# A change to a kernel

A Trainium2 kernel in raw Bass. Each change is traced through the code before it is run; then its result is given, and at the end why.

## The inputs

From the reference program:

~~~python
D_MODEL = 1024
BATCH = 1
SEQ = 512
DEPTH = 2
N_EVEN = (DEPTH + 1) // 2
N_ODD = DEPTH // 2
A_HEADS = 8
A_HEAD_DIM = 64
IDX_HEADS = 4
IDX_DIM = 64
TOPK_MAX = 256
Q_BLOCK = 128
B_HEADS = 4
B_DK = 64
B_DV = 128
GLA_RANK = 16
GLA_TAU = 16.0
GLA_CHUNK = 64
C_WIDTH = D_MODEL
CONV_WIDTH = 31
REL_BUCKETS = 32
REL_MAX_EXACT = 16
REL_MAX_DIST = 128
EPS = 1e-6
A_W = A_HEADS * A_HEAD_DIM
B_KW = B_HEADS * B_DK
B_VW = B_HEADS * B_DV
EVEN_SPLIT = [A_W, A_W, A_W, A_W,
              IDX_HEADS * IDX_DIM, IDX_DIM, IDX_HEADS,
              B_KW, B_KW, B_VW, B_VW, GLA_RANK]
EVEN_COLS = int(sum(EVEN_SPLIT))
ODD_SPLIT = [C_WIDTH, C_WIDTH, C_WIDTH]
ODD_COLS = int(sum(ODD_SPLIT))
MIX_W = A_W + B_VW
kernel_name = "hybrid_dsa_gla_conformer_block"
_drawn_inputs = setup_inputs
def setup_inputs(seed: int = 0) -> dict:
    key = jax.random.key(seed)
    ks = jax.random.split(key, 20)
    f32 = jnp.float32
    nrm = lambda k, shape, s: jax.random.normal(k, shape, f32) * s
    return {
        "x": nrm(ks[0], (BATCH, SEQ, D_MODEL), 1.0),
        "rel_bias": nrm(ks[1], (REL_BUCKETS, A_HEADS), 0.5),
        "norm_even": 1.0 + nrm(ks[2], (N_EVEN, D_MODEL), 0.02),
        "w_in_even": nrm(ks[3], (N_EVEN, D_MODEL, EVEN_COLS), D_MODEL ** -0.5),
        "w_gla_lr": nrm(ks[4], (N_EVEN, GLA_RANK, B_KW), GLA_RANK ** -0.5),
        "b_gla_lr": nrm(ks[5], (N_EVEN, B_KW), 0.1),
        "gla_norm": 1.0 + nrm(ks[6], (N_EVEN, B_DV), 0.02),
        "w_out_even": nrm(ks[7], (N_EVEN, MIX_W, D_MODEL), MIX_W ** -0.5),
        "norm_odd": 1.0 + nrm(ks[8], (N_ODD, D_MODEL), 0.02),
        "w_in_odd": nrm(ks[9], (N_ODD, D_MODEL, ODD_COLS), D_MODEL ** -0.5),
        "conv_w": nrm(ks[10], (N_ODD, CONV_WIDTH, C_WIDTH), CONV_WIDTH ** -0.5),
        "conv_b": nrm(ks[11], (N_ODD, C_WIDTH), 0.02),
        "conv_ln_g": 1.0 + nrm(ks[12], (N_ODD, C_WIDTH), 0.02),
        "conv_ln_b": nrm(ks[13], (N_ODD, C_WIDTH), 0.02),
        "w_out_odd": nrm(ks[14], (N_ODD, C_WIDTH, D_MODEL), C_WIDTH ** -0.5),
        "norm_f": 1.0 + nrm(ks[15], (D_MODEL,), 0.02),
    }
def setup_inputs(seed=0):
    import zlib
    import numpy as np
    out = dict(_drawn_inputs(seed))
    spreads = {}
    factors = {'norm_even': 2.949,
     'b_gla_lr': 2.97,
     'gla_norm': 6.568,
     'norm_odd': 6.336,
     'conv_b': 4.409,
     'conv_ln_g': 7.643,
     'conv_ln_b': 8.0,
     'norm_f': 2.864}
    for name, (base, spread) in spreads.items():
        noise = np.random.default_rng([zlib.crc32(name.encode()), seed]).standard_normal(out[name].shape)
        drawn = base * np.exp(spread * noise) if base else spread * noise
        out[name] = __import__('jax').numpy.asarray(drawn.astype(out[name].dtype))
    for name, factor in factors.items():
        out[name] = (out[name] * factor).astype(out[name].dtype)
    return out
~~~

## The kernel

This version passes the check below. Parts that the changes do not touch are left out, as marked.

~~~python
from contextlib import ExitStack
import concourse.bass as bass
from concourse import mybir
F32 = mybir.dt.float32
F32R = mybir.dt.float32r
BF16 = mybir.dt.bfloat16
I32 = mybir.dt.int32
U8 = mybir.dt.uint8
ALU = mybir.AluOpType
ACT = mybir.ActivationFunctionType
AX = mybir.AxisListType
P = 128
D = 1024
S = 512
KC = D // P
TB = S // P
HALF = S // 2
EPS = 1e-6
AH, AD = 8, 64
IH, ID = 4, 64
# ... lines 21 to 37 left out
C_QB = C_WI + IH
C_KB = C_QB + BH * DK
C_VB = C_KB + BH * DK
# ... lines 41 to 47 stand in the diff
    for d in range(S):
        if d < MAXEX:
            b = d
# ... lines 51 to 54 left out
def plan_slots():
    a = lambda m, c: ("a", (0,), [(0, m, c, 256)])
    b = lambda m, c, ks: [("b", ks[0:4], [(0, m, c, 512)]), ("b", ks[4:8], [(0, m, c, 512)])]
    up = tuple(range(KC))
    s = [("a", (0,), [(0, "e", C_QI, P), (P, "e", C_QI + P, P)]),
         ("a", (0,), [(0, "e", C_KI, ID + IH), (ID + IH, "e", C_LR, RANK)]),
         a("e", C_QB), a("e", C_KB)]
# ... lines 62 to 68 stand in the diff
    s += b("oo", 0, up) + b("oo", 512, up)
    return s
def hybrid_trunk(nc, x, rel_bias, norm_even, w_in_even, w_gla_lr, b_gla_lr, gla_norm, w_out_even,
                 norm_odd, w_in_odd, conv_w, conv_b, conv_ln_g, conv_ln_b, w_out_odd, norm_f, out):
# ... lines 73 to 81 stand in the diff
            if S_ODD <= j < S_OO:
                c0 = pieces[0][2]
                if c0 < D:
                    CHUNK[j] = c0 // P
                    evac_by += ["val", "act"]
                else:
                    GATE[j] = (c0 - 2 * D) // P
# ... lines 89 to 100 stand in the diff
        raw_full[j] = n_in[j % 2]
    ctx = ExitStack()
# ... lines 103 to 108 stand in the diff
        w_hi = [sb(f"w_hi{i}", [P, 2048], F32R) for i in range(3)]
        w_lo = [sb(f"w_lo{i}", [P, 2048], F32R) for i in range(3)]
        hT_hi = sb("hT_hi", [P, KC, S], F32R)
        hT_lo = sb("hT_lo", [P, KC, S], F32R)
        r_x = sb("r_x", [P, 4096])
        r_oa = sb("r_oa", [P, 2048])
# ... lines 115 to 124 stand in the diff
        ident_bf = sb("ident_bf", [P, P], BF16)
        ones = sb("ones", [P, P])
        level_mask = sb("level_mask", [P, 6, P], U8)
        NROW = CW + 4
        pvec = sb("pvec", [P, KC, NROW])
        pb3 = sb("pb3", [P, 4])
# ... lines 131 to 138 left out
        stat = sb("stat", [P, 16])
        half_sq = sb("half_sq", [P, 2 * TB])
# ... lines 141 to 153 left out
        x_t = r_x[:].rearrange("p (t d) -> p t d", t=TB)
# ... lines 155 to 195 left out
        prod = [r_g[:, 512 * i:512 * i + 512] for i in range(4)]
        pool_acc = [r_g[:, 2048 + 512 * i:2560 + 512 * i] for i in range(4)]
        quad_diag = [[r_vb[:, 1024 + P * (2 * i + a):1024 + P * (2 * i + a + 1)] for a in range(2)] for i in range(2)]
        u_rows = [t[:].rearrange("p (g t) -> p g t", g=4) for t in (r_att, r_ka)]
        ln_sq = [(r_qkb if c < 4 else r_va)[:, 512 * (c % 4):512 * (c % 4) + 512] for c in range(KC)]
# ... lines 201 to 206 stand in the diff
            last = bias_tab[:, h, w - 1:w]
            return bass.AP(last.tensor, last.offset, [list(last.ap[0]), [-1, w]])
        def cols_k(t, c0, c1):
            return t[:].rearrange("p (k n) -> p k n", k=KC)[:, :, c0:c1]
        def hx(tb, c):
            return (oa if c < 4 else ob)[:, tb, P * (c % 4):P * (c % 4) + P]
        bias_rows = nc.dram_tensor("bias_rows", [AH, S + P], F32, kind="Internal").ap()
        bank = [ctx.enter_context(nc.psum_tensor(f"bank{i}", [P, 512], F32)) for i in range(8)]
# ... lines 215 to 219 left out
        lr_zero = sem("lr_zero")
        raw_in = [sem(f"raw_in{i}") for i in range(2)]
# ... lines 222 to 227 stand in the diff
        pool_chain = sem("pool_chain")
        first_raw = sem("first_raw")
# ... lines 230 to 232 left out
        hi_ready = sem("hi_ready")
        lo_ready = sem("lo_ready")
        squares = sem("squares")
        half_squares = sem("half_squares")
        var_ready = sem("var_ready")
# ... lines 238 to 243 left out
        hT_in_bank = sem("hT_in_bank")
        hT_hi_ready = sem("hT_hi_ready")
        hT_ready = sem("hT_ready")
        half_used = sem("half_used")
        group_done = sem("group_done")
        act_emptied = sem("act_emptied")
        dve_emptied = sem("dve_emptied")
# ... lines 251 to 272 left out
        ob_summed = sem("ob_summed")
# ... lines 274 to 276 left out
        qk_done = sem("qk_done")
# ... lines 278 to 284 left out
        oa_emptied = sem("oa_emptied")
# ... lines 286 to 309 left out
        mixed_a = sem("mixed_a")
# ... lines 311 to 329 left out
        NSTEP = TB * AH
        ATT_S0 = S_GB
# ... lines 332 to 341 stand in the diff
            b = (4 + (FIRST[S_ODD] + c // 2) % 4) if half == 0 else c // 2
            return bank[b][:, HALF * (c % 2):HALF * (c % 2) + HALF]
# ... lines 344 to 351 stand in the diff
            return QUAD_CHUNKS.index(c) + 1
        block = ctx.enter_context(nc.Block())
        @block.sync
        def _(sp):
            x_rows = x[0].rearrange("(t p) d -> t p d", p=P)
            for t in (0, 1):
                sp.dma_start(x_t[:, t, :], x_rows[t]).then_inc(x_in[t], 16)
            sp.dma_start(even_rows[:], norm_even.rearrange("a (c p) -> (a c) p", p=P)).then_inc(even_in, 16)
            raw_0 = w_raw[0][:].rearrange("p (k n) -> p k n", k=KC)
            src_0 = WSRC["e"].rearrange("(k p) n -> p k n", p=P)[:, :, C_QI:C_QI + 2 * P]
            sp.dma_start(raw_0[:, 0:4, :], src_0[:, 0:4, :]).then_inc(first_raw, 16)
            sp.dma_start(raw_0[:, 4:KC, :], src_0[:, 4:KC, :]).then_inc(raw_in[0], 16)
            for t in (2, 3):
# ... lines 365 to 370 stand in the diff
                    if kind == "a":
                        dst = w_raw[j % 2][:].rearrange("p (k n) -> p k n", k=KC)[:, :, at:at + n]
                        src = WSRC[m].rearrange("(k p) n -> p k n", p=P)[:, :, c0:c0 + n]
# ... lines 374 to 376 left out
                    sp.dma_start(dst, src).then_inc(raw_in[j % 2], 16)
# ... lines 378 to 392 left out
            for j in range(3, NS):
                if j == 4:
                    sp.wait_ge(ki_ready, 1)
                    sp.dma_start(kiT[ID:2 * ID, :], kiT[0:ID, :]).then_inc(ki_twice, 16)
                if j == 5:
                    sp.wait_ge(rev_ready, 1)
                    sp.dma_start(bias_rows, bias_by_dist).then_inc(bias_stored, 16)
                if j in TABLE_HEADS:
                    sp.wait_ge(bias_stored, 16)
                    sp.wait_ge(normed, 2 * TB)
                    h0, h1 = TABLE_HEADS[j]
# ... lines 404 to 410 stand in the diff
                    sp.wait_ge(quad_rows_ready, 1)
                    for g in range(4):
                        for q in range(4):
                            sp.dma_start(quad_w[32 * q:32 * q + 32, g, :, :],
                                         quad_rows[32 * g:32 * g + 32, q, :, :]).then_inc(quad_w_in, 16)
                c = j - S_ODD - 4
                if c in QUAD_CHUNKS:
                    sp.wait_ge(u_ready, c + 1)
# ... lines 419 to 430 left out
            for t in range(TB):
                for half in range(2):
                    cols = slice(512 * half, 512 * half + 512)
# ... lines 434 to 437 left out
        def _(pool):
            chain = [0]
            def link(ins):
                chain[0] += 1
                ins.then_inc(pool_chain, 1)
                pool.wait_ge(pool_chain, chain[0])
# ... lines 444 to 459 left out
            def rsqrt(first, last, ready, value, done):
                pool.wait_ge(ready, value)
                nc.gpsimd.tensor_tensor(rstd[:, first:last], stat[:, first:last], minus_half[:, first:last],
                                        ALU.pow).then_inc(done, 1)
            def split_lo(j):
                pool.wait_ge(hi_ready, j)
                if j >= 3:
                    wait_slot_used(pool, j - 3)
                if j == 1:
# ... lines 469 to 475 stand in the diff
                if i == 0:
                    pool.wait_ge(hi_ready, j)
                    wait_slot_used(pool, j - 3)
                ins = nc.gpsimd.tensor_tensor(w_lo[j % 3][:, cols], w_raw[j % 2][:, cols],
                                              w_hi[j % 3][:, cols].bitcast(F32), ALU.subtract)
                if i == 3:
                    ins.then_inc(lo_ready, 1)
# ... lines 483 to 512 left out
            def diff(it):
# ... lines 514 to 518 left out
                if it == "k":
                    dv = dst.rearrange("p (b c) -> p b c", c=P)
                    bv = bsum.rearrange("p (b c) -> p b c", c=P)
                    last = bv[:, :, P - 1:P].to_broadcast([P, 8, P])
# ... lines 523 to 530 left out
            def add_products(c):
                for k in range(1, POOL_TAPS):
# ... lines 533 to 536 left out
                    nc.gpsimd.tensor_tensor(pool_acc[c % 4], pool_acc[c % 4], prod[m % 4], ALU.add).then_inc(pool_added, 1)
            def add_outputs():
                for i, (dst, a, b, c) in enumerate(((0, 0, 1, 2), (1, 2, 3, 4), (2, 4, 5, 6))):
                    pool.wait_ge(conv_done, c)
                    nc.gpsimd.tensor_tensor(prod[dst], conv_y(a), conv_y(b), ALU.add).then_inc(y_added, 1)
                    if i == 1:
                        pool.wait_ge(y_added, 2)
                        nc.gpsimd.tensor_tensor(prod[0], prod[0], prod[1], ALU.add).then_inc(y_added, 1)
# ... lines 545 to 551 stand in the diff
                    for i in range(3):
                        pool.wait_ge(lnsq_ready, 2 * i + 2)
                        nc.gpsimd.tensor_tensor(ln_sq[2 * i], ln_sq[2 * i], ln_sq[2 * i + 1],
                                                ALU.add).then_inc(lnsq_paired, 1)
# ... lines 556 to 589 left out
        def _(act):
            chain = [0]
            def link(ins):
                chain[0] += 1
# ... lines 594 to 612 stand in the diff
                    nc.scalar.activation(hT_hi[:, c, HALF * half:HALF * half + HALF], half_bank(half, c), ACT.Copy,
                                         scale=scale(c)).then_inc(hT_hi_ready, 1)
            def empty(g, dst, rows=P, scale=1.0, func=ACT.Copy):
                act.wait_ge(group_done, g + 1)
                nc.scalar.activation(dst, proj_bank(g)[0:rows, :], func, scale=scale).then_inc(act_emptied, 1)
            def row_square(t, buf):
                act.wait_ge(x_in[t], 16)
                nc.scalar.activation(buf, x_t[:, t, :], ACT.Square, accum_out=stat[:, t:t + 1]).then_inc(squares, 1)
# ... lines 621 to 642 left out
            def soft(n):
# ... lines 644 to 647 left out
                nc.scalar.activation(prob[n % 2][:, 0:w], logit[n % 2][:, 0:w], ACT.Exp, bias=neg_max[:, n:n + 1],
                                     accum_out=row_sum[:, n:n + 1]).then_inc(prob_ready, 1)
            for s_ in range(S_OE):
# ... lines 651 to 660 left out
                elif s_ == 2:
                    empty(g, qbT[:, 0:S], scale=DK ** -0.5)
                    act.wait_ge(wi_T, 1)
                    nc.scalar.activation(wi[:], bank[6][:, 0:TB * (RANK + IH)].rearrange(
                        "p (t c) -> p t c", t=TB)[:, :, 0:IH], ACT.Copy,
                        scale=ID ** -0.5 * IH ** -0.5).then_inc(wi_ready, 1)
# ... lines 667 to 693 left out
                elif S_QA <= s_ < S_VA:
                    its = ITEM_STEP.get(s_ + 1, [])
                    c = 2 * (s_ - S_QA) if s_ < S_KA else 2 * (s_ - S_KA)
                    if s_ == S_QA:
# ... lines 698 to 700 left out
                        for q in range(4):
                            rows = slice(32 * q, 32 * q + 32)
# ... lines 703 to 722 left out
                elif s_ >= ATT_S0:
# ... lines 724 to 734 left out
                    if s_ == S_GB + 1:
                        act.wait_ge(act_emptied, evacs_through(FIRST[S_GB] + 3, "act"))
                        nc.scalar.activation(r_vb[:], r_vb[:], ACT.Silu).then_inc(gates_silu, 1)
# ... lines 738 to 745 stand in the diff
                    n = TB * half + t
                    if n0 + n:
                        act.wait_ge(half_squares, n0 + n)
# ... lines 749 to 765 stand in the diff
                act.wait_ge(u_ready, c + 1)
                for k in range(POOL_TAPS):
                    tap, m = PE_TAPS + k, (POOL_TAPS - 1) * c + k - 1
                    src, w = upad[c % NPAD][:, tap:tap + S], pvec[:, c, tap:tap + 1]
# ... lines 770 to 781 left out
            for s_ in range(S_ODD, S_OO):
                split_hi(s_ + 2)
                g = FIRST[s_]
                if s_ in CHUNK:
# ... lines 786 to 790 left out
                    for a in range(N_QUADS[c]):
                        for q in range(4):
                            nc.scalar.activation(quad_diag[c % 2][a][:, 32 * q:32 * q + 32], ident_4[:], ACT.Copy,
                                                 scale=quad_w[:, q, a, c:c + 1]).then_inc(diag_ready, 1)
# ... lines 795 to 822 left out
            for c in range(KC):
# ... lines 824 to 827 left out
                else:
                    wait_slot_used(act, S_OO - 1)
# ... lines 830 to 832 left out
            for s_ in range(S_OO, NS - 2):
                split_hi(s_ + 2)
            def final_left(t):
                act.wait_ge(rstd_ready, 2 * TB + t + 1)
# ... lines 837 to 844 stand in the diff
            chain = [0]
            def link(ins):
                chain[0] += 1
                ins.then_inc(dve_chain, 1)
                dve.wait_ge(dve_chain, chain[0])
            def scale_rows(t, count):
                dve.wait_ge(rstd_ready, count)
                nc.vector.tensor_scalar(oa[:, t, :], x_t[:, t, 0:512], rstd[:, t:t + 1], None,
                                        ALU.mult).then_inc(normed, 1)
                nc.vector.tensor_scalar(ob[:, t, :], x_t[:, t, 512:], rstd[:, t:t + 1], None,
                                        ALU.mult).then_inc(normed, 1)
            def row_variance(t, n0, half):
                dve.wait_ge(half_squares, n0 + TB * half + t + 1)
                v = stat[:, t:t + 1]
                if half == 0:
                    link(nc.vector.tensor_scalar(v, half_sq[:, t:t + 1], 1.0 / D, EPS, ALU.mult, ALU.add))
# ... lines 861 to 872 stand in the diff
                    cols = slice(HALF * half, HALF * half + HALF)
                    nc.vector.scalar_tensor_tensor(
                        out=hT_lo[:, c, cols], in0=half_bank(half, c), scalar=scale(c),
                        in1=hT_hi[:, c, cols].bitcast(F32), op0=ALU.mult, op1=ALU.subtract).then_inc(hT_ready, 1)
# ... lines 877 to 910 left out
            for b in range(NB):
                lo_d, hi_d = starts[b], starts[b + 1]
                last = nc.vector.tensor_copy(bias_by_dist[:, P + lo_d:P + hi_d],
# ... lines 914 to 961 left out
            EARLY_ROUNDS = ROUNDS - 8
# ... lines 963 to 1092 left out
            dve.wait_ge(oa_emptied, TB - 1)
            nc.vector.tensor_tensor(oa[:, 0:TB - 1, :], oa[:, 0:TB - 1, :], gate_a[:, 0:TB - 1, :],
                                    ALU.mult).then_inc(mixed_a, 1)
            empty_oa(TB - 1)
            dve.wait_ge(oa_emptied, TB)
# ... lines 1098 to 1104 stand in the diff
                        g = FIRST[s0 + 2 * half] + t
                        dve.wait_ge(group_done, g + 1)
                        xs = x_t[:, t, 512 * half:512 * half + 512]
                        nc.vector.tensor_tensor(xs, proj_bank(g)[:], xs, ALU.add).then_inc(dve_emptied, 1)
# ... lines 1109 to 1111 left out
                        if half:
                            if t == 0:
                                for u in range(TB):
# ... lines 1115 to 1146 stand in the diff
                ins = nc.vector.memset(upad[i][:, 0:CW - 1], 0.0)
            link(ins)
            chunk_slots = sorted(CHUNK, key=lambda j: CHUNK[j])
            def glu(c):
                g = FIRST[chunk_slots[c]]
                dve.wait_ge(act_emptied, evacs_through(g + 1, "act"))
# ... lines 1153 to 1254 left out
                    norm_scale(c + 2)
            m_low(KC - 1)
# ... lines 1257 to 1263 stand in the diff
                dve.wait_ge(rstd_ready, 2 * TB + t + 1)
                dve.wait_ge(weighted, TB + t + 1)
                nc.vector.tensor_scalar(x_t[:, t, 512:], x_weighted[:, t, 512:], rstd[:, t:t + 1], None,
                                        ALU.mult).then_inc(y_right, 1)
            residual(S_OO, lambda t, half: row_variance(t, 2 * TB, half), final_rows, weigh)
# ... lines 1269 to 1282 stand in the diff
            def even_rows_in(t):
                half = t // 2
                if half:
                    pe.wait_ge(even_ready, 1)
                    pe.wait_ge(hT_ready, 4)
# ... lines 1288 to 1320 left out
            def slot_ready(j):
                pe.wait_ge(lo_ready, j + 1)
            def group_a(j, i, between={}, signal={}):
# ... lines 1324 to 1326 left out
                wh = w_hi[j % 3][:].rearrange("p (k n) -> p k n", k=KC)
                wl = w_lo[j % 3][:].rearrange("p (k n) -> p k n", k=KC)
                passes = ((wh, hT_hi), (wh, hT_lo), (wl, hT_hi))
                order = [(k, q) for k in range(KC) for q in range(3)]
# ... lines 1331 to 1337 left out
                        ins.then_inc(signal[n + 1], 1)
                ins.then_inc(group_done, 1)
# ... lines 1340 to 1346 stand in the diff
                wl = w_lo[j % 3][:].rearrange("p (k n) -> p k n", k=4)
                for i in range(*part):
                    k = ks[i]
                    if hT_base is not None:
                        pe.wait_ge(hT_ready, hT_base + (i if first else 4 + i) + 1)
                    for q, (h, w) in enumerate(((hT_hi, wh), (hT_hi, wl), (hT_lo, wh))):
                        ins = nc.tensor.matmul(proj_bank(g)[:], h[:, k, P * t:P * t + P], w[:, i, :],
                                               start=(first and i == 0 and q == 0), stop=(final and i == 3 and q == 2))
                if part[1] == 4:
                    if final:
                        ins.then_inc(group_done, 1)
                    elif t == TB - 1:
                        ins.then_inc(half_used, 1)
            def first_products(half, ks, q, begins=False, ends=False):
                wh = w_hi[0][:].rearrange("p (k n) -> p k n", k=KC)
                wl = w_lo[0][:].rearrange("p (k n) -> p k n", k=KC)
# ... lines 1363 to 1531 left out
            for s_ in range(3, S_OE):
# ... lines 1533 to 1544 left out
                else:
                    for t in range(TB):
                        for half in range(2):
# ... lines 1548 to 1550 left out
                            unit_b(s_, t, part=(2 * half, 2 * half + 2))
                            if n <= 0:
                                qk_pair(2 * n + 2)
                            if n >= 0:
# ... lines 1555 to 1583 stand in the diff
                    bank_free(g)
                cols = slice(HALF * half, HALF * half + HALF)
                wh = w_hi[S_ODD % 3][:].rearrange("p (k n) -> p k n", k=KC)
                wl = w_lo[S_ODD % 3][:].rearrange("p (k n) -> p k n", k=KC)
# ... lines 1588 to 1688 left out
    for i, (shape, dtype) in enumerate(_OUTS):
# ... lines 1690 to 1694 left out
~~~

## The check

Each version is built for the chip and then run in the instruction-level simulator with its race detector on. The run must end, and the outputs must be finite and agree with the reference within bounds. A version can fail by a data race, a semaphore race, a deadlock, NaN or inf, wrong values, a read of memory that it has not written, or a refusal by the build. The simulator fills memory that was never written with NaN and refuses most reads of bytes that still belong to an earlier tile.

## Change 1, to the kernel above

~~~diff
--- before.py
+++ after.py
@@ -41,7 +41,7 @@
 C_GB = C_VB + BH * DV
 C_LR = C_GB + BH * DV
 M_KI = ID + RANK + IH
-B_FIRST = (4, 5, 6, 7, 0, 1, 2, 3)
+MIX = ("late b", "late a", "s1", "s2", "s3", "early a", "s4")
 def bucket_starts():
     import math
     first = {}
@@ -62,7 +62,7 @@
     s += b("e", C_VB, up)
     s += [a("e", C_QA), a("e", C_QA + 256), a("e", C_KA), a("e", C_KA + 256)]
     s += b("e", C_VA, up) + b("e", C_GB, up) + b("e", C_GA, up)
-    s += b("oe", 0, B_FIRST) + b("oe", 512, B_FIRST)
+    s += [("s", up[4:8], [(0, "oe", 0, 512)]), ("s", up[0:4], [(0, "oe", 0, 512)])] + [("t", (), [])] * (len(MIX) - 2)
     vg = lambda c: ("a", (0,), [(0, "o", c * P, P), (P, "o", D + c * P, P)])
     gate = lambda n: a("o", 2 * D + n * 256)
     s += [vg(c) for c in range(KC)] + [gate(n) for n in range(4)]
@@ -73,9 +73,10 @@
     SLOTS = plan_slots()
     NS = len(SLOTS)
     WSRC = {"e": w_in_even[0], "oe": w_out_even[0], "o": w_in_odd[0], "oo": w_out_odd[0]}
-    S_VB, S_QA, S_KA, S_VA, S_GB, S_GA, S_OE, S_ODD, S_OO = 4, 6, 8, 10, 12, 14, 16, 20, 32
+    S_VB, S_QA, S_KA, S_VA, S_GB, S_GA, S_OE, S_ODD, S_OO = 4, 6, 8, 10, 12, 14, 16, 23, 35
     FIRST, evac_by = {}, []
     CHUNK, GATE = {}, {}
+    BEGINS = [j for j, slot in enumerate(SLOTS) if slot[0] == "b" and (j < S_OE) == (j % 2 == 0)]
     for j, (kind, ks, pieces) in enumerate(SLOTS):
         if kind == "a":
             FIRST[j] = len(evac_by)
@@ -89,12 +90,12 @@
                     evac_by += ["act", "act"]
             else:
                 evac_by += ["act"] if j == 1 else ["act", "act"]
-        elif j % 2 == 0:
+        elif j in BEGINS:
             FIRST[j] = FIRST[j + 1] = len(evac_by)
             evac_by += ["residual" if j >= S_OE else "act"] * TB
     def evacs_through(g, who):
         return sum(1 for e in evac_by[:g + 1] if e == who)
-    R_MIX, R_ODD, R_OUT = 2 * KC, 3 * KC, 5 * KC
+    R_ODD, R_OUT = 2 * KC, 4 * KC
     raw_full, n_in = {}, [0, 0]
     for j, (_, ks, pieces) in enumerate(SLOTS):
         n_in[j % 2] += 16 * len(pieces) if j else 16
@@ -103,6 +104,10 @@
     with ctx:
         def sb(name, shape, dt=F32):
             return ctx.enter_context(nc.sbuf_tensor(name, shape, dt))
+        def shared(name, shape):
+            with nc.sbuf_tensor(name, shape, F32) as plain:
+                pass
+            return plain, sb(name + "_split", shape, F32R)
         def sem(name):
             return ctx.enter_context(nc.semaphore(name))
         w_raw = [sb(f"w_raw{i}", [P, 2048]) for i in range(2)]
@@ -115,10 +120,10 @@
         r_ob = sb("r_ob", [P, 2048])
         r_qa = sb("r_qa", [P, 2048])
         r_ka = sb("r_ka", [P, 4 * (S + 4)])
-        r_va = sb("r_va", [P, 2048])
+        r_va, r_va_split = shared("r_va", [P, 2048])
         r_vb = sb("r_vb", [P, 2048])
         r_qkb = sb("r_qkb", [P, 2048])
-        r_g = sb("r_g", [P, 4096])
+        r_g, r_g_split = shared("r_g", [P, 4096])
         r_att = sb("r_att", [P, 4 * (S + 4)])
         neg_mask = sb("neg_mask", [P, 1280], BF16)
         ident = sb("ident", [P, P])
@@ -201,6 +206,12 @@
         gate_s = lambda c: (r_qa if c < 4 else r_ka)[:, 512 * (c % 4):512 * (c % 4) + 512]
         nf_row = r_att[:, 0:D]
         sq_junk = r_att[:, D:2 * D]
+        late_b = r_vb[:, 0:1024]
+        s1 = r_qkb[:, 0:1024]
+        s2, s2_lo, s2_hi = r_g[:, 1024:2048], r_g_split[:, 1024:2048], r_g_split[:, 2048:3072]
+        s3, s3_lo, s3_hi = r_g[:, 0:1024], r_g_split[:, 0:1024], r_g_split[:, 3072:4096]
+        s4, s4_lo, s4_hi = r_va[:, 0:1024], r_va_split[:, 0:1024], r_va_split[:, 1024:2048]
+        mix_junk = r_qkb[:, 1024:1536]
         AT_REL = KC * NROW + 4
         ROW_NO, ROW_CB, ROW_LG, ROW_LB = CW, CW + 1, CW + 2, CW + 3
         def bias_cols(h, w):
@@ -222,6 +233,22 @@
         bias_stored = sem("bias_stored")
         table_in = sem("table_in")
         x_again = sem("x_again")
+        b12_in = sem("b12_in")
+        b22_in = sem("b22_in")
+        t1_ready = sem("t1_ready")
+        t2_ready = sem("t2_ready")
+        t3_ready = sem("t3_ready")
+        t4_ready = sem("t4_ready")
+        mixed_T = sem("mixed_T")
+        mix_hi = sem("mix_hi")
+        mix_low = sem("mix_low")
+        late_kept = sem("late_kept")
+        s1_ready = sem("s1_ready")
+        s2_ready = sem("s2_ready")
+        s3_ready = sem("s3_ready")
+        s4_ready = sem("s4_ready")
+        mix_unit = sem("mix_unit")
+        mix_added = sem("mix_added")
         nf_in = sem("nf_in")
         out_done = sem("out_done")
         pool_const = sem("pool_const")
@@ -332,10 +359,16 @@
         def wait_slot_used(eng, j):
             if SLOTS[j][0] == "a":
                 eng.wait_ge(group_done, FIRST[j] + (1 if j == 1 else 2))
-            elif j % 2:
+            elif S_OE <= j < S_ODD:
+                eng.wait_ge(mix_unit, 2 * (j - S_OE) + 2)
+            elif j in BEGINS:
+                eng.wait_ge(half_used, BEGINS.index(j) + 1)
+            else:
                 eng.wait_ge(group_done, FIRST[j] + TB)
-            else:
-                eng.wait_ge(half_used, sum(1 for i in range(0, j + 1, 2) if SLOTS[i][0] == "b"))
+        def raw(j):
+            if S_OE + 2 <= j < S_ODD:
+                return {S_OE + 2: w_raw[0], S_OE + 3: r_qa, S_OE + 4: r_att, S_OE + 5: w_raw[1], S_OE + 6: r_ka}[j][:, 0:2048]
+            return w_raw[j % 2][:]
         def proj_bank(g):
             return bank[g % 4 + (4 if g >= FIRST[S_ODD] else 0)]
         def odd_bank(half, c):
@@ -344,8 +377,6 @@
         def even_bank(half, c):
             b = (4, 5, 6, 7)[c // 2] if half == 0 else (2, 3, 4, 5)[c // 2]
             return bank[b][:, HALF * (c % 2):HALF * (c % 2) + HALF]
-        def mixed_bank(n):
-            return (FIRST[S_OE] + n) % 4 if n < 4 else n
         m_bank = lambda c: bank[(2, 3, 0)[c % 3]]
         JOB = {S_ODD + 1 + c: c for c in range(KC)}
         def quad_no(c):
@@ -365,6 +396,8 @@
                 sp.dma_start(x_t[:, t, :], x_rows[t]).then_inc(x_in[t], 16)
             def load(j):
                 kind, ks, pieces = SLOTS[j]
+                if kind == "t":
+                    return
                 if j >= 2:
                     sp.wait_ge(lo_ready, j - 1)
                 for at, m, c0, n in pieces:
@@ -404,7 +437,14 @@
                     rows = bias_rows[h0:h1, 1:1 + S]
                     src = bass.AP(rows.tensor, rows.offset, [[1, P], [S + P, h1 - h0], [1, S]])
                     sp.dma_start(bias_tab[:, h0:h1, :], src).then_inc(table_in, 16)
+                if j == S_OE:
+                    sp.wait_ge(ob_summed, TB)
+                    sp.dma_start(r_att[:, 0:2048].rearrange("p (k n) -> p k n", k=4), WSRC["oe"].rearrange(
+                        "(k p) n -> p k n", p=P)[:, 4:KC, 512:1024]).then_inc(b12_in, 16)
                 if j == S_OE + 2:
+                    sp.wait_ge(qk_done, NSTEP)
+                    sp.dma_start(r_ka[:, 0:2048].rearrange("p (k n) -> p k n", k=4), WSRC["oe"].rearrange(
+                        "(k p) n -> p k n", p=P)[:, 0:4, 512:1024]).then_inc(b22_in, 16)
                     sp.wait_ge(logit_ready, NSTEP)
                     sp.dma_start(x_t, x[0].rearrange("(t p) d -> p t d", p=P)).then_inc(x_again, 16)
                 if j == 10:
@@ -469,7 +509,7 @@
                     v = lambda t: t[:].rearrange("p (k n) -> p k n", k=KC)[:, :, 0:M_KI]
                 else:
                     v = lambda t: t[:]
-                nc.gpsimd.tensor_tensor(v(w_lo[j % 3]), v(w_raw[j % 2]), v(w_hi[j % 3]).bitcast(F32),
+                nc.gpsimd.tensor_tensor(v(w_lo[j % 3]), v(raw(j)), v(w_hi[j % 3]).bitcast(F32),
                                         ALU.subtract).then_inc(lo_ready, 1)
             def quarter_lo(j, i):
                 cols = slice(512 * i, 512 * i + 512)
@@ -545,7 +585,15 @@
             for s_ in range(NS):
                 if s_ == S_OO - 3:
                     add_outputs()
-                if s_ == S_OE + 3:
+                if s_ == S_OE:
+                    pool.wait_ge(b12_in, 16)
+                    pool.wait_ge(lo_ready, S_OE + 1)
+                    nc.gpsimd.tensor_tensor(w_raw[0][:], r_att[:, 0:2048], w_raw[0][:], ALU.subtract).then_inc(t1_ready, 1)
+                    pool.wait_ge(t1_ready, 1)
+                    pool.wait_ge(b22_in, 16)
+                    nc.gpsimd.tensor_tensor(r_att[:, 0:2048], r_att[:, 0:2048], r_ka[:, 0:2048],
+                                            ALU.subtract).then_inc(t3_ready, 1)
+                if s_ == S_ODD - 1:
                     for t in range(TB):
                         rsqrt(t, t + 1, var_ready, TB + t + 1, rstd_ready)
                 if s_ == S_OO - 1:
@@ -594,19 +642,25 @@
                 ins.then_inc(act_chain, 1)
                 act.wait_ge(act_chain, chain[0])
             def split_hi(j):
-                act.wait_ge(raw_in[j % 2], raw_full[j])
+                if j == S_OE + 2:
+                    act.wait_ge(t1_ready, 1)
+                elif j == S_OE + 3:
+                    act.wait_ge(t2_ready, 1)
+                elif j == S_OE + 4:
+                    act.wait_ge(t3_ready, 1)
+                elif j == S_OE + 5:
+                    act.wait_ge(t4_ready, 1)
+                elif j == S_OE + 6:
+                    act.wait_ge(b22_in, 16)
+                else:
+                    act.wait_ge(raw_in[j % 2], raw_full[j])
                 if j >= 3:
                     wait_slot_used(act, j - 3)
                 if j == 1:
                     v = lambda t: t[:].rearrange("p (k n) -> p k n", k=KC)[:, :, 0:M_KI]
                 else:
                     v = lambda t: t[:]
-                nc.scalar.activation(v(w_hi[j % 3]), v(w_raw[j % 2]), ACT.Copy).then_inc(hi_ready, 1)
-            def hT_high(base, order, bank_of, scale):
-                for n, c in enumerate(order):
-                    act.wait_ge(hT_in_bank, base + n + 1)
-                    nc.scalar.activation(hT_hi[:, c, :], bank[bank_of(n)][:], ACT.Copy,
-                                         scale=scale(c)).then_inc(hT_hi_ready, 1)
+                nc.scalar.activation(v(w_hi[j % 3]), v(raw(j)), ACT.Copy).then_inc(hi_ready, 1)
             def half_high(base, half, half_bank, scale, chunks=range(KC)):
                 for c in chunks:
                     act.wait_ge(hT_in_bank, base + KC * half + c - c % 2 + 2)
@@ -738,8 +792,57 @@
             act.wait_ge(act_emptied, evacs_through(FIRST[S_GA] + 2, "act"))
             nc.scalar.activation(gate_a[:, 0:TB - 1, :], gate_a[:, 0:TB - 1, :], ACT.Silu).then_inc(gates_silu, 1)
             empty(FIRST[S_GA] + TB - 1, gate_a[:, TB - 1, :], func=ACT.Silu)
+            b_norm = pb3[:, 2:3]
+            def two_chunks(b):
+                return bank[b][:].rearrange("p (c t) -> p c t", c=2)
+            def four_chunks(t):
+                return t.rearrange("p (c t) -> p c t", c=4)
             wait_slot_used(act, S_OE - 1)
-            hT_high(R_MIX, B_FIRST, mixed_bank, lambda c: 1.0 if c < 4 else pb3[:, 2:3])
+            for n in range(2):
+                act.wait_ge(mixed_T, n + 1)
+                nc.scalar.activation(hT_hi[:, 4 + 2 * n:6 + 2 * n, HALF:S], two_chunks(n), ACT.Copy,
+                                     scale=b_norm).then_inc(mix_hi, 1)
+                nc.scalar.activation(late_b[:, 512 * n:512 * n + 512], bank[n][:], ACT.Copy,
+                                     scale=b_norm).then_inc(late_kept, 1)
+            for n in range(2):
+                act.wait_ge(mixed_T, 5 + n)
+                nc.scalar.activation(hT_hi[:, 2 * n:2 * n + 2, 0:HALF], two_chunks(4 + n), ACT.Copy).then_inc(mix_hi, 1)
+            split_hi(S_OE + 2)
+            for n in range(2):
+                act.wait_ge(mixed_T, 7 + n)
+                nc.scalar.activation(hT_hi[:, 2 * n:2 * n + 2, HALF:S], two_chunks(n), ACT.Copy).then_inc(mix_hi, 1)
+            act.wait_ge(s1_ready, 1)
+            nc.scalar.activation(hT_hi[:, 4:KC, 0:HALF], four_chunks(s1), ACT.Copy).then_inc(mix_hi, 1)
+            split_hi(S_OE + 3)
+            act.wait_ge(s2_ready, 2)
+            nc.scalar.activation(s2_hi, s2, ACT.Copy).then_inc(mix_hi, 1)
+            split_hi(S_OE + 4)
+            act.wait_ge(s3_ready, 2)
+            nc.scalar.activation(s3_hi, s3, ACT.Copy).then_inc(mix_hi, 1)
+            split_hi(S_OE + 5)
+            act.wait_ge(s4_ready, 2)
+            nc.scalar.activation(s4_hi, s4, ACT.Copy).then_inc(mix_hi, 1)
+            def mix_square(t, half, n, added):
+                act.wait_ge(mix_added, added)
+                if n:
+                    act.wait_ge(half_squares, n)
+                nc.scalar.activation(mix_junk, x_t[:, t, 512 * half:512 * half + 512], ACT.Square,
+                                     accum_out=half_sq[:, TB * half + t:TB * half + t + 1]).then_inc(half_squares, 1)
+            odd_row = lambda c: pvec[:, c, ROW_NO:ROW_NO + 1]
+            mix_square(2, 0, 0, 3)
+            mix_square(3, 0, 1, 4)
+            split_hi(S_OE + 6)
+            mix_square(0, 1, 2, 9)
+            mix_square(1, 1, 3, 10)
+            split_hi(S_ODD)
+            mix_square(0, 0, 4, 11)
+            mix_square(1, 0, 5, 12)
+            split_hi(S_ODD + 1)
+            mix_square(2, 1, 6, 13)
+            act.wait_ge(mix_unit, 12)
+            half_high(R_ODD, 0, odd_bank, odd_row)
+            mix_square(3, 1, 7, 14)
+            half_high(R_ODD, 1, odd_bank, odd_row)
             def row_squares(base, n0, half, squared=lambda t: None, rows=range(TB)):
                 for t in rows:
                     act.wait_ge(dve_emptied, base + TB * half + t + 1)
@@ -749,17 +852,6 @@
                     nc.scalar.activation(sq_junk[:, 0:512], x_t[:, t, 512 * half:512 * half + 512], ACT.Square,
                                          accum_out=half_sq[:, n:n + 1]).then_inc(half_squares, 1)
                     squared(t)
-            odd_row = lambda c: pvec[:, c, ROW_NO:ROW_NO + 1]
-            for s_ in range(S_OE, S_ODD):
-                split_hi(s_ + 2)
-                if s_ == S_ODD - 2:
-                    row_squares(0, 0, 0)
-            row_squares(0, 0, 1, rows=range(TB - 1))
-            act.wait_ge(group_done, FIRST[S_ODD - 1] + 2)
-            half_high(R_ODD, 0, odd_bank, odd_row)
-            row_squares(0, 0, 1, rows=(TB - 1,))
-            wait_slot_used(act, S_ODD - 1)
-            half_high(R_ODD, 1, odd_bank, odd_row)
             def products(c):
                 if c >= 4:
                     act.wait_ge(conv_done, c - 3)
@@ -837,8 +929,8 @@
                 act.wait_ge(weighted, t + 1)
                 nc.scalar.activation(x_t[:, t, 0:512], x_weighted[:, t, 0:512], ACT.Copy,
                                      scale=rstd[:, t:t + 1]).then_inc(y_left, 1)
-            row_squares(2 * TB, 2 * TB, 0)
-            row_squares(2 * TB, 2 * TB, 1, squared=lambda t: t and final_left(t - 1))
+            row_squares(0, 2 * TB, 0)
+            row_squares(0, 2 * TB, 1, squared=lambda t: t and final_left(t - 1))
             final_left(TB - 1)
         @block.vector
         def _(dve):
@@ -861,12 +953,6 @@
                 else:
                     nc.vector.scalar_tensor_tensor(out=v, in0=half_sq[:, TB + t:TB + t + 1], scalar=1.0 / D,
                                                    in1=v, op0=ALU.mult, op1=ALU.add).then_inc(var_ready, 1)
-            def hT_low(base, order, bank_of, scale):
-                for n, c in enumerate(order):
-                    dve.wait_ge(hT_hi_ready, base + n + 1)
-                    nc.vector.scalar_tensor_tensor(
-                        out=hT_lo[:, c, :], in0=bank[bank_of(n)][:], scalar=scale(c),
-                        in1=hT_hi[:, c, :].bitcast(F32), op0=ALU.mult, op1=ALU.subtract).then_inc(hT_ready, 1)
             def half_low(base, half, half_bank, scale, chunks=range(KC)):
                 for c in chunks:
                     dve.wait_ge(hT_hi_ready, base + KC * half + c - c % 2 + 2)
@@ -1098,7 +1184,76 @@
             dve.wait_ge(act_emptied, evacs_through(FIRST[S_GA] + TB - 1, "act"))
             nc.vector.tensor_tensor(oa[:, TB - 1, :], oa[:, TB - 1, :], gate_a[:, TB - 1, :],
                                     ALU.mult).then_inc(mixed_a, 1)
-            hT_low(R_MIX, B_FIRST, mixed_bank, lambda c: 1.0 if c < 4 else pb3[:, 2:3])
+            b_norm = pb3[:, 2:3]
+            def two_chunks(b):
+                return bank[b][:].rearrange("p (c t) -> p c t", c=2)
+            def four_chunks(t):
+                return t.rearrange("p (c t) -> p c t", c=4)
+            def low_of_bank(b, cs, cols, hi):
+                dve.wait_ge(mix_hi, hi)
+                nc.vector.scalar_tensor_tensor(out=hT_lo[:, cs, cols], in0=two_chunks(b), scalar=1.0,
+                                               in1=hT_hi[:, cs, cols].bitcast(F32), op0=ALU.mult,
+                                               op1=ALU.subtract).then_inc(mix_low, 1)
+            def low_in_place(s, s_lo, s_hi, hi):
+                dve.wait_ge(mix_hi, hi)
+                nc.vector.tensor_tensor(s_lo, s, s_hi.bitcast(F32), ALU.subtract).then_inc(mix_low, 1)
+            def mix_add(b, t, half, unit):
+                dve.wait_ge(mix_unit, unit)
+                xs = x_t[:, t, 512 * half:512 * half + 512]
+                nc.vector.tensor_tensor(xs, bank[b][:], xs, ALU.add).then_inc(mix_added, 1)
+            EARLY, LATE = slice(0, HALF), slice(HALF, S)
+            for n in range(2):
+                cs = slice(4 + 2 * n, 6 + 2 * n)
+                dve.wait_ge(late_kept, n + 1)
+                dve.wait_ge(mix_hi, n + 1)
+                nc.vector.tensor_tensor(hT_lo[:, cs, LATE], four_chunks(late_b)[:, 2 * n:2 * n + 2, :],
+                                        hT_hi[:, cs, LATE].bitcast(F32), ALU.subtract).then_inc(mix_low, 1)
+            for n in range(2):
+                cols = slice(512 * n, 512 * n + 512)
+                dve.wait_ge(mixed_T, 3 + n)
+                nc.vector.scalar_tensor_tensor(out=s3[:, cols], in0=bank[2 + n][:], scalar=b_norm, in1=late_b[:, cols],
+                                               op0=ALU.mult, op1=ALU.subtract).then_inc(s3_ready, 1)
+            for n in range(2):
+                cols = slice(512 * n, 512 * n + 512)
+                dve.wait_ge(mix_hi, 3 + n)
+                dve.wait_ge(s3_ready, n + 1)
+                nc.vector.tensor_tensor(s2[:, cols], bank[4 + n][:], s3[:, cols], ALU.add).then_inc(s2_ready, 1)
+            for n in range(2):
+                low_of_bank(4 + n, slice(2 * n, 2 * n + 2), EARLY, 3 + n)
+            for n in range(2):
+                low_of_bank(n, slice(2 * n, 2 * n + 2), LATE, 5 + n)
+            dve.wait_ge(s2_ready, 2)
+            nc.vector.tensor_tensor(s1, s2, late_b, ALU.add).then_inc(s1_ready, 1)
+            dve.wait_ge(t1_ready, 1)
+            dve.wait_ge(b22_in, 16)
+            nc.vector.tensor_tensor(r_qa[:], r_ka[:, 0:2048], w_raw[0][:], ALU.subtract).then_inc(t2_ready, 1)
+            dve.wait_ge(s1_ready, 1)
+            dve.wait_ge(mix_hi, 7)
+            nc.vector.tensor_tensor(hT_lo[:, 4:KC, EARLY], four_chunks(s1), hT_hi[:, 4:KC, EARLY].bitcast(F32),
+                                    ALU.subtract).then_inc(mix_low, 1)
+            for n in range(2):
+                cols = slice(512 * n, 512 * n + 512)
+                nc.vector.tensor_tensor(s4[:, cols], bank[n][:], s2[:, cols], ALU.subtract).then_inc(s4_ready, 1)
+            dve.wait_ge(x_again, 16)
+            low_in_place(s2, s2_lo, s2_hi, 8)
+            mix_add(6, 2, 0, 1)
+            mix_add(7, 3, 0, 2)
+            dve.wait_ge(t2_ready, 1)
+            dve.wait_ge(lo_ready, S_OE + 2)
+            nc.vector.tensor_tensor(w_raw[1][:], w_raw[1][:], r_qa[:], ALU.subtract).then_inc(t4_ready, 1)
+            dve.wait_ge(mix_added, 2)
+            mix_add(4, 2, 0, 3)
+            mix_add(5, 3, 0, 4)
+            low_in_place(s3, s3_lo, s3_hi, 9)
+            mix_add(2, 0, 1, 5)
+            mix_add(3, 1, 1, 6)
+            mix_add(6, 2, 1, 7)
+            dve.wait_ge(s4_ready, 2)
+            low_in_place(s4, s4_lo, s4_hi, 10)
+            mix_add(7, 3, 1, 8)
+            dve.wait_ge(mix_added, 6)
+            mix_add(6, 0, 1, 9)
+            mix_add(7, 1, 1, 10)
             def residual(s0, variance, scaled_rows, added=lambda t, half: None):
                 for half in range(2):
                     for t in range(TB):
@@ -1115,32 +1270,39 @@
                                     variance(u, 0)
                             variance(t, 1)
                 scaled_rows(TB - 1)
-            dve.wait_ge(x_again, 16)
-            def add_rows(half, t):
-                dve.wait_ge(group_done, FIRST[S_OE + 2 * half] + t + 1)
-                xs = x_t[:, t, 512 * half:512 * half + 512]
-                nc.vector.tensor_tensor(xs, proj_bank(FIRST[S_OE + 2 * half] + t)[:], xs, ALU.add).then_inc(dve_emptied, 1)
+            def mean_square(t):
+                first = 0 if t >= 2 else 1
+                dve.wait_ge(half_squares, t - 1 if t >= 2 else t + 3)
+                link(nc.vector.tensor_scalar(stat[:, t:t + 1], half_sq[:, TB * first + t:TB * first + t + 1], 1.0 / D, EPS,
+                                             ALU.mult, ALU.add))
+            def mix_variance(t):
+                last = 1 if t >= 2 else 0
+                dve.wait_ge(half_squares, 5 + t)
+                nc.vector.scalar_tensor_tensor(out=stat[:, t:t + 1], in0=half_sq[:, TB * last + t:TB * last + t + 1],
+                                               scalar=1.0 / D, in1=stat[:, t:t + 1], op0=ALU.mult,
+                                               op1=ALU.add).then_inc(var_ready, 1)
             odd_row = lambda c: pvec[:, c, ROW_NO:ROW_NO + 1]
             def odd_low(half, chunks):
                 half_low(R_ODD, half, odd_bank, odd_row, chunks)
-            for t in range(TB):
-                add_rows(0, t)
-            add_rows(1, 0)
-            for t in range(TB):
-                row_variance(t, 0, 0)
-            row_variance(0, 0, 1)
-            add_rows(1, 1)
+            mean_square(2)
+            mean_square(3)
+            mix_add(6, 0, 0, 11)
+            mean_square(0)
+            mean_square(1)
+            mix_variance(0)
+            mix_add(7, 1, 0, 12)
             scale_rows(0, TB + 1)
-            row_variance(1, 0, 1)
+            mix_variance(1)
             scale_rows(1, TB + 2)
-            add_rows(1, 2)
-            row_variance(2, 0, 1)
+            dve.wait_ge(mix_added, 8)
+            mix_add(2, 2, 1, 13)
+            mix_variance(2)
             odd_low(0, (0, 1))
             scale_rows(2, TB + 3)
             odd_low(0, (2, 3))
-            add_rows(1, 3)
+            mix_add(3, 3, 1, 14)
             odd_low(0, (4, 5, 6, 7))
-            row_variance(3, 0, 1)
+            mix_variance(3)
             scale_rows(3, TB + 4)
             odd_low(1, range(KC))
             for i in range(NPAD):
@@ -1257,7 +1419,7 @@
             dve.wait_ge(nf_in, 16)
             def weigh(t, half):
                 cols = slice(512 * half, 512 * half + 512)
-                dve.wait_ge(dve_emptied, 2 * TB + TB * half + t + 1)
+                dve.wait_ge(dve_emptied, TB * half + t + 1)
                 nc.vector.tensor_tensor(x_weighted[:, t, cols], x_t[:, t, cols], nf_row[:, cols],
                                         ALU.mult).then_inc(weighted, 1)
             def final_rows(t):
@@ -1269,14 +1431,6 @@
         @block.tensor
         def _(pe):
             pe.wait_ge(pool_chain, 2)
-            def transpose_blocks(order, blocks, ready, bank_of):
-                for n, t in blocks:
-                    ready(n, t)
-                    ins = nc.tensor.transpose(bank[bank_of(n)][:, P * t:P * t + P], hx(t, order[n]), ident[:])
-                    if t == TB - 1:
-                        ins.then_inc(hT_in_bank, 1)
-            LOW, HIGH = range(4), range(4, KC)
-            ROWS_1 = [(n, t) for part in (LOW, HIGH) for t in range(TB) for n in part]
             def keep_clock(n, dst):
                 for _ in range(n):
                     nc.tensor.matmul(dst[:, 0:P], ident_bf[:], ident_bf[:], start=True, stop=True)
@@ -1340,7 +1494,7 @@
             def unit_b(j, t, part=(0, 4), hT_base=None):
                 g = FIRST[j] + t
                 ks = SLOTS[j][1]
-                first, final = j % 2 == 0, j % 2 == 1
+                first, final = j in BEGINS, j not in BEGINS
                 if first and part[0] == 0:
                     bank_free(g)
                 wh = w_hi[j % 3][:].rearrange("p (k n) -> p k n", k=4)
@@ -1555,29 +1709,77 @@
                                 attend(n)
             attend(NSTEP - 1)
             pv(NSTEP - 1)
-            pe.wait_ge(act_emptied, evacs_through(FIRST[S_OE] - 1, "act"))
+            def quad_transposes(first_chunk, first_t, first_bank):
+                for n in range(2):
+                    for c in range(2):
+                        for t in range(2):
+                            at = HALF * c + P * t
+                            ins = nc.tensor.transpose(bank[first_bank + n][:, at:at + P],
+                                                      hx(first_t + t, first_chunk + 2 * n + c), ident[:])
+                    ins.then_inc(mixed_T, 1)
+            def mix_operand(n, i, t):
+                cols, early, late = slice(HALF * i + P * t, HALF * i + P * t + P), slice(P * t, P * t + P), \
+                    slice(HALF + P * t, HALF + P * t + P)
+                if MIX[n] in ("late a", "late b"):
+                    c = i + (4 if MIX[n] == "late b" else 0)
+                    return hT_hi[:, c, late], hT_lo[:, c, late]
+                if MIX[n] in ("early a", "s1"):
+                    c = i + (4 if MIX[n] == "s1" else 0)
+                    return hT_hi[:, c, early], hT_lo[:, c, early]
+                hi, lo = {"s2": (s2_hi, s2_lo), "s3": (s3_hi, s3_lo), "s4": (s4_hi, s4_lo)}[MIX[n]]
+                return hi[:, cols], lo[:, cols]
+            MIX_BANK = {"late b": 6, "late a": 4, "s1": 2, "s2": 6, "s3": 6, "early a": 6, "s4": 2}
+            SPLIT = {"late b": 2, "late a": 6, "s1": 7, "s2": 8, "s3": 9, "early a": 4, "s4": 10}
+            FREED = {"s2": 1, "s3": 7, "early a": 9, "s4": 5}
+            def mixed_unit(n, t):
+                name = MIX[n]
+                j = S_OE + n
+                if name == "late a":
+                    pe.wait_ge(s2_ready, 2)
+                elif name == "s1":
+                    pe.wait_ge(s3_ready, 2)
+                elif name in FREED:
+                    pe.wait_ge(mix_added, FREED[name] + t)
+                b = bank[MIX_BANK[name] + t]
+                wh = w_hi[j % 3][:].rearrange("p (k n) -> p k n", k=4)
+                wl = w_lo[j % 3][:].rearrange("p (k n) -> p k n", k=4)
+                pe.wait_ge(mix_hi, SPLIT[name])
+                for q in range(3):
+                    if q == 2:
+                        pe.wait_ge(mix_low, SPLIT[name])
+                    for i in range(4):
+                        hi, lo = mix_operand(n, i, t)
+                        ins = nc.tensor.matmul(b[:], lo if q == 2 else hi, (wl if q == 1 else wh)[:, i, :],
+                                               start=(n < 3 and q == 0 and i == 0), stop=(q == 2 and i == 3),
+                                               skip_group_check=True)
+                ins.then_inc(mix_unit, 1)
+            pe.wait_ge(act_emptied, evacs_through(FIRST[S_GA] + TB - 1, "act"))
             pe.wait_ge(mixed_b, TB)
-            def rows_mixed(n, t):
-                if n >= 4:
-                    pe.wait_ge(mixed_a, 1 if t < TB - 1 else 2)
-                if n == 7:
-                    pe.wait_ge(oa_emptied, TB)
-            transpose_blocks(B_FIRST, ROWS_1, rows_mixed, mixed_bank)
+            quad_transposes(4, 2, 0)
+            quad_transposes(4, 0, 2)
+            pe.wait_ge(mixed_a, 1)
+            quad_transposes(0, 0, 4)
             def odd_rows(half):
                 if half:
-                    pe.wait_ge(dve_emptied, 2 * TB)
+                    pe.wait_ge(mix_added, 14)
                 for t in (2 * half, 2 * half + 1):
                     for c in range(KC):
                         pe.wait_ge(normed, 2 * (TB + t) + (1 if c < 4 else 2))
                         ins = nc.tensor.transpose(odd_bank(half, c)[:, P * (t % 2):P * (t % 2) + P], hx(t, c), ident[:])
                         if t % 2:
                             ins.then_inc(hT_in_bank, 1)
-            for s_ in range(S_OE, S_ODD):
-                slot_ready(s_)
-                for t in range(TB):
-                    if s_ == S_ODD - 1 and t == TB - 1:
+            for n in range(len(MIX)):
+                slot_ready(S_OE + n)
+                for t in range(2):
+                    if n == 0 and t == 1:
+                        pe.wait_ge(mix_low, 2)
+                        pe.wait_ge(late_kept, 2)
+                        pe.wait_ge(mixed_a, 2)
+                        quad_transposes(0, 2, 0)
+                        pe.wait_ge(oa_emptied, TB)
+                    if n == len(MIX) - 1 and t == 1:
                         odd_rows(0)
-                    unit_b(s_, t, hT_base=R_MIX if s_ < S_OE + 2 and t == 0 else None)
+                    mixed_unit(n, t)
             def group_half(i, half, between={}):
                 g = FIRST[S_ODD] + i
                 if half == 0:
~~~

### Trace

1. The hunks in order.
- `B_FIRST` becomes `MIX`.
- The four "b" slots of `oe` become two "s" slots and five empty "t" slots. `S_ODD` is 23 and `S_OO` is 35.
- `BEGINS` replaces the parity test, and `R_MIX` goes.
- `shared` makes F32R twins of `r_va` and `r_g`.
- New views are `late_b`, `s1`, `s2`, `s3`, `s4` and `mix_junk`. Sixteen semaphores are new.
- `wait_slot_used` gains a case for slots 16 to 22, and `raw` has cases for slots 18 to 22.
- SP loads `r_att` and `r_ka` with weight quarters.
- Pool makes t1 and t3.
- ACT gets high splits, `late_kept` and `mix_square`.
- DVE gets the sums, low splits, t2, t4 and 14 `mix_add`.
- The `dve_emptied` bases drop by 8.
- PE gets `quad_transposes` and `mixed_unit` on banks 0 to 7.

2. Slot counts. Two "s" and five "t" slots fill 16 to 22. Eight `vg` and four gates fill 23 to 34, and "oo" fills 35 to 38. `BEGINS` gives, by even parity below `S_OE`, restricted to kind "b", 4, 10, 12, 14 (6 to 9 are "a"). Above it gives 35 and 37. `half_used` for slot 35 needs index 4 + 1 = 5, after four earlier halves, so it matches. `FIRST[S_ODD]` drops by 8, a multiple of 4, so the bank rotation is unchanged.

3. Is the algebra right? Name the weight quarters: slot 16 holds rows 4-7 left (W21), slot 17 rows 0-3 left (W11), `r_att` W22 and `r_ka` W12. Then t1 = W22-W21, t2 = W12-t1, t3 = W22-W12 and t4 = W11-t2. Data: s3 = early b - late b, s2 = early a + s3, s1 = s2 + late b, s4 = late a - s2. This is the Winograd form with both s3 and t3 negated. U2 = late b·W21 + s2·t2 and U3 = U2 + s3·t3. Late left is late b·W21 + late a·W11. Late right is U2 + s1·t1 + s4·W12. Early left is U3 + early a·t4. Early right is U3 + s1·t1. All four are the right sums.

4. Do the banks carry those sums? `MIX_BANK` puts late b, s2, s3 and early a on 6/7, late a on 4/5, and s1 and s4 on 2/3. `start` is set only for n < 3, so banks 6/7 start at n=0 and 2/3 at n=2, then accumulate. Adds: units 1-2 and 3-4 go to late left, 5-6 to early right, 7-8 to late right, 9-10 to early right, 11-12 to early left, 13-14 to late right. They agree with step 3.

5. Is each accumulator read before its next write? s2 waits `mix_added` 1+t, s3 7+t, early a 9+t, s4 5+t. Add 1 is bank 6, 7 is bank 6, 9 is bank 6, 5 is bank 2; with t=1 the next one is bank 7, 7, 7, 3. Repeated `x_t` updates have DVE waits at 2, 6 and 8. These edges close.

6. Raw buffers. t1 is written to `w_raw[0]` after `lo_ready` 17, so slot 16 is split. DVE's t2 waits `t1_ready` and `b22_in`. t4 waits `lo_ready` 18, so slot 17 is split before `w_raw[1]` changes. Slot 23 loads `w_raw[1]` after `lo_ready` 22, that is after slot 21, its last user. Slot 24 waits 23. `r_ka` is loaded after `qk_done` NSTEP, and `r_qa` is written after that DMA. Earlier uses of `r_att` are in omitted lines. These close as far as printed.

7. Transposed banks. `quad_transposes(4, 2, 0)` fills banks 0/1, `(4, 0, 2)` fills 2/3, `(0, 0, 4)` fills 4/5: `mixed_T` 1 to 6. The second use of banks 0/1 waits `mix_low` 2 and `late_kept` 2, after ACT's last reads of late b; DVE takes late b from `late_b`. Banks 2/3 have one reader, the s3 operation, and unit s1 waits `s3_ready` 2. Both pairs close.

8. Banks 4/5 have three readers. ACT takes the high part (`mix_hi` 3, 4). DVE takes `nc.vector.tensor_tensor(s2[:, cols], bank[4 + n][:], s3[:, cols], ALU.add)` with `s2_ready` 1, 2. After these, DVE runs `low_of_bank(4 + n, slice(2 * n, 2 * n + 2), EARLY, 3 + n)`, which reads `two_chunks(b)` of banks 4 and 5 and raises `mix_low` to 3 and 4. What holds PE off until those last reads are done?

9. The next writer is `mixed_unit(1, t)`, late a, into bank `4 + t`. Its waits before the first matmul are `pe.wait_ge(s2_ready, 2)`, `pe.wait_ge(mix_hi, 6)` and `slot_ready(17)`. `s2_ready` 2 fires at the s2 operation with n=1, ahead of both low reads. `mix_low` 6 is awaited only `if q == 2`, after eight matmuls (q=0 and q=1, four each), the first with start set, have been issued into bank 4. PE's earlier `mix_low` waits are value 2, which is late b only.

10. Could another chain carry the missing edge? `mix_hi` 5 and 6 come from ACT after `mixed_T` 7, 8 and `split_hi(18)`. That split waits `t1_ready` and slot 15's groups. PE's transposes for `mixed_T` 7, 8 wait `mix_low` 2, `late_kept` 2 and `mixed_a` 2; all the DVE increments there precede s2. `lo_ready` 18 comes from Pool, which before it waits on `hi_ready` and slot use, among others; `t1_ready` also waits for `b12_in`, whose DMA follows `ob_summed`. None follows the low reads of banks 4/5. `s1_ready` would follow their issue, but PE does not need it until n=2.

11. So DVE's read of bank 4 for early a's low part and PE's start matmul into bank 4 have no order. For bank 5, unit t=0 already waits `mix_low` 6 at q=2, so t=1 is covered; the gap is bank 4 alone. The Trainium skill's PSUM page says that a TensorE write and a VectorE read on one bank and quadrant at once raise a collision and must be semaphore-guarded by bank. Usual timing may keep them apart, since two units run first, but no increment does.

12. Remaining places. `odd_rows(0)` comes after s4 unit t=0, which needed `mix_low` 10, after DVE's reads of banks 0/1. ACT's half 0 waits `mix_unit` 12. No wait cycle shows: t4 needs only `lo_ready` 18, and s2's unit needs adds 1 and 2, which need units 1 and 2.

13. Forecast: the arithmetic, counts and slots hold, and the run should end. The certain gap is bank 4 between `low_of_bank(4, ...)` and late a's first matmuls, which the race detector should report.

Verdict before the run: it fails with a data race (chance of passing: 13 in 100).

### Result

The version failed with a data race.

~~~text
PsumBankConflict: PSUM bank conflict (core 0): PE WRITE(bank4) and the earlier DVE READ(bank4) both use PSUM bank 4, partitions 0-31, and nothing orders them: the earlier instruction is DVE instruction #423 and engine PE is only synchronized with DVE instructions through #422.
Prior Instruction I-2406 : DVE TensorScalarPtr wait:S[mix_hi]>=3 out=[dt.float32r@hT_lo_set:[[4096, 128], [512, 2], [1, 256]]] in=[dt.float32@bank4_set:[[512, 128], [1, 512]], 1, dt.float32@hT_hi_set:[[4096, 128], [512, 2], [1, 256]]] op0=AluOpType.mult reverse0=False op1=AluOpType.subtract reverse1=False apply_transpose=False is_tensor_scalar_addr=False is_scalar_tensor_tensor=True is_tensor_tensor_scan=False negate_second_output=False  update:S[mix_low]++1
Current Instruction I-4699 :  PE Matmult wait:S[mix_hi]>=6 out=[dt.float32@bank4_set:[[512, 128], [1, 512]]] in=[dt.float32r@w_hi2_set:[[2048, 128], [1, 512]], dt.float32r@hT_hi_set+256:[[4096, 128], [1, 128]]] start_tensor_calc=True stop_tensor_calc=False tile_size=(128, 128) tile_position=(0, 0) 
~~~

## Trying a fix

Steps 8 to 11 found this fault. DVE #423, which waits `mix_hi` 3 and raises `mix_low`, is `low_of_bank(4, ...)`; `s2_ready` 2 brings PE only through #422. I-4699, waiting `mix_hi` 6, starts late a in bank 4, so PE must first wait for both low reads, `mix_low` 4.

~~~diff
--- before.py
+++ after.py
@@ -1737,4 +1737,5 @@
                 if name == "late a":
                     pe.wait_ge(s2_ready, 2)
+                    pe.wait_ge(mix_low, 4)
                 elif name == "s1":
                     pe.wait_ge(s3_ready, 2)
~~~

The wait puts late a's first matmul after DVE's last reads of banks 4 and 5. It adds no cycle: those reads need `mix_hi` 3 and 4, which rest on `mixed_T` 5 and 6, sent before any unit. Counts and space are unchanged. The other printed bank reuses have their waits. The remaining risk is a fault in later units that the stop concealed, mainly where a buffer's other users stand in left-out lines. Chance of passing: 76 in 100.

The patched version failed with a data race.

~~~text
RaceCondition: Single-core race (core 0)
WRITE(r_g_split) without proper synchronization with prior op READ(r_g) which is DVE instruction #430, but this WRITE is only synchronized with DVE instructions through #428.
Prior Instruction I-2421 : DVE TensorTensor out=[dt.float32@r_va_set:[[2048, 128], [1, 512]]] in=[dt.float32@bank0_set:[[512, 128], [1, 512]], dt.float32@r_g_set+1024:[[4096, 128], [1, 512]]] op=AluOpType.subtract  update:S[s4_ready]++1
Current Instruction I-2425 : DVE TensorTensor wait:S[mix_hi]>=8 out=[dt.float32r@r_g_split_set+1024:[[4096, 128], [1, 1024]]] in=[dt.float32@r_g_set+1024:[[4096, 128], [1, 1024]], dt.float32@r_g_split_set+2048:[[4096, 128], [1, 1024]]] op=AluOpType.subtract  update:S[mix_low]++1
~~~

### A second try, on top of the first

The bank conflict is gone, so the first try's cause and patch held; a fault that it hid now shows. #430 is the first s4 subtraction, which reads `s2` at `r_g` 1024. I-2425 is `low_in_place(s2, s2_lo, s2_hi, 8)`, which overwrites those bytes through the twin `r_g_split`. Counting on from #423: two more bank reads and s1 make #427, t2 is #428, s1's low part #429. `mix_hi` 8 follows ACT's `split_hi(S_OE + 3)`, which waited `t2_ready`, hence #428 and no further. Queue order alone does not satisfy the check. The change's own placing of s4 just before the overwrite set this off. DVE must wait for both s4 reads, `s4_ready` 2; the existing wait stands too late. `low_in_place` of s3 and of s4 are already ordered by `mix_hi` 9 and 10.

~~~diff
--- before.py
+++ after.py
@@ -1236,4 +1236,5 @@
                 nc.vector.tensor_tensor(s4[:, cols], bank[n][:], s2[:, cols], ALU.subtract).then_inc(s4_ready, 1)
             dve.wait_ge(x_again, 16)
+            dve.wait_ge(s4_ready, 2)
             low_in_place(s2, s2_lo, s2_hi, 8)
             mix_add(6, 2, 0, 1)
~~~

`s4_ready` reaches 2 only when both s4 subtractions have ended, so the overwrite follows #430 and its successor. Both stand earlier in DVE's queue and need nothing from the overwrite, so no deadlock arises. No count or space changes. The printed repeats on `x_t`, `stat` and the other in-place splits have their waits. The risk is a further hidden race, above all in `r_g` or `r_va` against left-out users. Chance of passing: 73 in 100.

The patched version passed the check.

The run confirms both waits together; the patched version was not run on a chip. Both patches cure by ordering the last read before the overwrite. The first also holds late a's t=0 for bank 5's low read, and the second makes DVE wait for both s4 reads before the in-place split. Those reads and the split already stand in this order on DVE's queue, and neither run shows that a chip would overlap them; what is shown is that the check asks for the wait. The later `dve.wait_ge(s4_ready, 2)` is now redundant. "two more bank reads" should be three: `low_of_bank` on banks 5, 0 and 1.

## Why change 1 failed

A bank is free for TensorE only after its last reader. Before the change, each mixed bank had one low read, and `pe.wait_ge(hT_ready, hT_base + (i if first else 4 + i) + 1)` counted it before the first overwriting matmul. The Trainium skill's PSUM page says that a TensorE write and a VectorE read at once on one bank and quadrant collide, giving an error and wrong data. On a chip the run could therefore raise that error and give wrong values whenever the two overlap; how often they would was not measured.

The second rule comes from the second message: the check wants a wait or an explicit drain to order a read before a later overwrite of the same bytes even when both are VectorE instructions, also when the overwrite goes through a twin tensor. Before the change the low parts went to `hT_lo`, a buffer of their own, so no split overwrote its source.

The trace in hindsight. The forecast was right about the failure but incomplete. Steps 8 and 9 decided it, and step 10's search for another edge and step 11's limit to bank 4 hold. No step compared the two s4 reads of `s2` with the in-place split of `s2`, which the second run reported.

Step 12's sentence on `odd_rows(0)` states an order that holds, but for banks that half 0 does not use, so it does not show that half 0 is safe. For half 0 the code has `b = (4 + (FIRST[S_ODD] + c // 2) % 4)`, which is banks 4 to 7. They are protected by `normed` of at least 9, raised by `scale_rows(0, TB + 1)` after add 12. Step 12 is false in saying that t4 needs only `lo_ready` 18: DVE also waits for `t2_ready` 1, and t4 stands after adds 1 and 2 on its queue. None of these depends on t4, so no wait cycle follows.

Steps 6 and 10 lean partly on left-out lines. The failing runs did not settle the algebra of step 3; the patched version keeps it and agrees with the reference within the check's bounds.

To carry over. When TensorE reuses a PSUM bank that other engines read, check that the waits before the first overwriting matmul follow every reader's end, directly or through a chain of other waits. A wait that follows only an earlier read, or that is placed after the first matmuls, does not do this. When a compute instruction overwrites bytes that earlier instructions read, such as a split in place, this check wants every such read ordered before it by a wait or an explicit drain, directly or through a chain, those on the same engine included.
